# A change to a kernel

A Trainium2 kernel in raw Bass. Each change is traced through the code before it is run; then its result is given, and at the end why.

## The inputs

From the reference program:

~~~python
D_MODEL = 1024
BATCH = 1
SEQ = 256
DEPTH = 2
CTX_LEN = 256
GRID_W = 64
NORM_EPS = 1e-6
POOL_WIDTH = 1024
POOL_WINDOWS = (2, 4, 8, 16)
POOL_GROUP = POOL_WIDTH // len(POOL_WINDOWS)
GLA_HEADS = 4
GLA_DK = 128
GLA_DV = 256
GLA_GATE_RANK = 16
GLA_TAU = 16.0
GLA_CHUNK = 64
MLA_HEADS = 8
MLA_Q_RANK = 384
MLA_KV_RANK = 256
MLA_NOPE = 128
MLA_ROPE = 64
MLA_V = 128
ROPE_BASE = 10000.0
Q_BLOCK = 128
N_BRANCH = 3
BRANCH_WIDTH = 1024
PEER_HEADS = 8
PEER_N_KEYS = 128
PEER_N_EXPERTS = PEER_N_KEYS * PEER_N_KEYS
PEER_TOPK = 16
PEER_QDIM = 256
PEER_HALF = PEER_QDIM // 2
PEER_BLOCK = 128
IN_SPLITS = (POOL_WIDTH, GLA_HEADS * GLA_DK, GLA_HEADS * GLA_DK, GLA_HEADS * GLA_DV, GLA_HEADS * GLA_DV,
             GLA_GATE_RANK, GLA_GATE_RANK, MLA_Q_RANK, MLA_KV_RANK, MLA_ROPE, N_BRANCH * D_MODEL)
IN_COLS = sum(IN_SPLITS)
kernel_name = "hybrid_pool_gla_mla_peer_diffusion_block"
F32 = jnp.float32
_drawn_inputs = setup_inputs
def setup_inputs(seed: int = 0) -> dict:
    key = jax.random.key(seed)
    ks = jax.random.split(key, 32)
    L, D = DEPTH, D_MODEL
    def nrm(k, shape, s):
        return jax.random.normal(k, shape, F32) * s
    return {
        "x": nrm(ks[0], (BATCH, SEQ, D), 1.0),
        "c": nrm(ks[1], (BATCH, D), 1.0),
        "ctx": nrm(ks[2], (BATCH, CTX_LEN, D), 1.0),
        "c_ctx": nrm(ks[3], (D,), 1.0),
        "ada_w": nrm(ks[4], (L, D, 6 * D), 0.5 * D ** -0.5),
        "ada_b": nrm(ks[5], (L, 6 * D), 0.02),
        "norm1_g": 1.0 + nrm(ks[6], (L, D), 0.02),
        "norm2_g": 1.0 + nrm(ks[7], (L, D), 0.02),
        "w_in": nrm(ks[8], (L, D, IN_COLS), D ** -0.5),
        "pool_w": nrm(ks[9], (L, len(POOL_WINDOWS), POOL_GROUP, POOL_GROUP), POOL_GROUP ** -0.5),
        "pool_scale": 1.0 + nrm(ks[10], (L, POOL_WIDTH), 0.1),
        "gla_gate_w": nrm(ks[11], (L, 2, GLA_GATE_RANK, GLA_HEADS * GLA_DK), GLA_GATE_RANK ** -0.5),
        "gla_gate_b": nrm(ks[12], (L, 2, GLA_HEADS * GLA_DK), 0.1),
        "gla_norm_g": 1.0 + nrm(ks[13], (L, GLA_DV), 0.02),
        "mla_q_norm_g": 1.0 + nrm(ks[14], (L, MLA_Q_RANK), 0.02),
        "mla_kv_norm_g": 1.0 + nrm(ks[15], (L, MLA_KV_RANK), 0.02),
        "mla_w_uq": nrm(ks[16], (L, MLA_Q_RANK, MLA_HEADS * (MLA_NOPE + MLA_ROPE)), MLA_Q_RANK ** -0.5),
        "mla_w_ukv": nrm(ks[17], (L, MLA_KV_RANK, MLA_HEADS * (MLA_NOPE + MLA_V)), MLA_KV_RANK ** -0.5),
        "branch_w": nrm(ks[18], (L, N_BRANCH, BRANCH_WIDTH, D), BRANCH_WIDTH ** -0.5),
        "w_out": nrm(ks[19], (L, D, D), D ** -0.5),
        "peer_wq": nrm(ks[20], (L, D, PEER_HEADS * PEER_QDIM), D ** -0.5),
        "peer_keys": nrm(ks[21], (L, 2, PEER_HEADS, PEER_N_KEYS, PEER_HALF), PEER_HALF ** -0.5),
        "peer_u": nrm(ks[22], (L, PEER_N_EXPERTS, D), D ** -0.5),
        "peer_v": nrm(ks[23], (L, PEER_N_EXPERTS, D), 1.0),
        "final_norm_g": 1.0 + nrm(ks[24], (D,), 0.02),
    }
def setup_inputs(seed=0):
    import zlib
    import numpy as np
    out = dict(_drawn_inputs(seed))
    spreads = {}
    factors = {'gla_norm_g': 3.505, 'mla_q_norm_g': 7.115, 'mla_kv_norm_g': 5.375, 'final_norm_g': 2.854}
    for name, (base, spread) in spreads.items():
        noise = np.random.default_rng([zlib.crc32(name.encode()), seed]).standard_normal(out[name].shape)
        drawn = base * np.exp(spread * noise) if base else spread * noise
        out[name] = __import__('jax').numpy.asarray(drawn.astype(out[name].dtype))
    for name, factor in factors.items():
        out[name] = (out[name] * factor).astype(out[name].dtype)
    return out
~~~

## The kernel

This version passes the check below. Parts that the changes do not touch are left out, as marked.

~~~python
from contextlib import ExitStack
import numpy as np
import concourse.bass as bass
from concourse import mybir
F32 = mybir.dt.float32
U32 = mybir.dt.uint32
ALU = mybir.AluOpType
ACT = mybir.ActivationFunctionType
AX_X = mybir.AxisListType.X
P = 128
DEPTH = 2
D = 1024
DC = D // P
T_CTX, T_LAT = 256, 256
T = T_CTX + T_LAT
TILES = T // P
# ... lines 17 to 19 left out
GLA_H, DK, DV, RANK, TAU, CHUNK = 4, 128, 256, 16, 16.0, 64
# ... lines 21 to 27 left out
QUAD = 512
HUGE = 3.0e38
C_TRI, C_ID, C_ONE, C_DUP, C_CS, C_IOTA = 0, 256, 384, 512, 640, 1152
C_N = 1168
V_ADAB, V_N1, V_N2, V_PS, V_QG, V_KVG, V_GLA, V_L = 0, 48, 56, 64, 72, 75, 77, 79
V_FG, V_C, V_CC, V_N = DEPTH * V_L, DEPTH * V_L + DC, DEPTH * V_L + 2 * DC, DEPTH * V_L + 3 * DC
SH1, SC1, G1, SH2, SC2, G2 = range(6)
# ... lines 35 to 37 left out
class Count:
# ... lines 39 to 41 left out
    def mark(self, sem, *keys):
        n = self.total[sem] = self.total.get(sem, 0) + 1
        for k in keys:
            assert k not in self.table, k
            self.table[k] = (sem, n)
        return self.sems[sem], 1
    def at(self, *key):
        if not self.known:
            return next(iter(self.sems.values())), 1
        sem, n = self.known[key]
# ... lines 52 to 57 stand in the diff
    with ctx:
        def sb(name, shape, dt=F32):
            return ctx.enter_context(nc.sbuf_tensor(name, shape, dt))
# ... lines 61 to 63 left out
        const = sb("const", [P, C_N])
        vec = sb("vec", [P, V_N])
        gate_w = sb("gate_w", [RANK + 1, 2, GLA_H * DK])
        W = [sb("weights0", [P, DC * QUAD]), None]
        XT = sb("xT", [P, DC, T])
        HT = sb("hT", [P, DC, T])
        GT = sb("glaT", [P, DC, T])
        BIG = 4 * DC * T
        R = sb("region", [P, DC * T * 2 + BIG + 6144])
        W[1] = R[:, 0:DC * QUAD]
# ... lines 74 to 77 left out
        Atok, Btok, Ctok, Dtok = (x.rearrange("p (t c) -> p t c", t=TILES) for x in rg)
        GTtok = GT[:, :, :].rearrange("p c t -> p (c t)").rearrange("p (t c) -> p t c", t=TILES)
        E = R[:, o0 + BIG:o0 + BIG + 6144]
# ... lines 81 to 87 stand in the diff
        ps = [ctx.enter_context(nc.psum_tensor(f"bank{n}", [P, 512], F32)) for n in range(BANKS)]
        tri = const[:, C_TRI:C_TRI + 256].rearrange("p (d t) -> p d t", d=2)
        ident = const[:, C_ID:C_ID + P]
# ... lines 91 to 95 left out
        def V(off, n, layer=0):
            return vec[:, layer * V_L + off:layer * V_L + off + n]
        def gla_buf(dirn, n):
            return E[:, (dirn * 4 + n) * 512:(dirn * 4 + n + 1) * 512].rearrange("p (h t) -> p h t", h=GLA_H)
        GQ, GK, GD, GA = range(4)
        state = E[:, 4096:6144].rearrange("p (d h v) -> p d h v", d=2, h=GLA_H)
        lr17 = E[0:RANK + 1, 0:1024].rearrange("p (d t) -> p d t", d=2)
        decay = sb("decay", [P, 2, GLA_H, 2])
        qd = E[:, 0:1536].rearrange("p (c t) -> p c t", c=3)
        kvd = E[:, 1536:2560].rearrange("p (c t) -> p c t", c=2)
# ... lines 106 to 111 stand in the diff
        ringslot = [R[:, n * 2 * D:(n + 1) * 2 * D] for n in range(RING)]
        E2 = E[:, SU:6144]
        pos = [0]
# ... lines 115 to 133 left out
        const_landed, x_landed, gatew_landed, stored = (sem(n) for n in (
# ... lines 135 to 159 left out
        def peer_base(layer):
            u = sum(len(tiles(n)) * UNITS for n in range(layer))
            return u, u + layer
        @block.sync
        def _(sp):
            sp.dma_start(const[:], d["const"]).then_inc(const_landed, 16)
            sp.dma_start(vec[:], d["vec"]).then_inc(const_landed, 16)
            sp.dma_start(XT[:], d["xT"].rearrange("(c p) t -> p c t", p=P)).then_inc(x_landed, 16)
            layer_now = -1
            for n, (key, src, last) in enumerate(quads_of):
                if key[0] != layer_now:
                    layer_now = key[0]
                    if layer_now:
                        sp.wait_ge(*at("full", layer_now - 1, "z", 1, TILES - 1))
                    sp.dma_start(gate_w[:], d["gate"][layer_now]).then_inc(gatew_landed, 16)
                if n >= 2:
                    sp.wait_ge(*at("full", *quads_of[n - 2][2]))
                if n >= 2 and n % 2 == 1 and quads_of[n - 2][0][0] != key[0]:
                    u = peer_base(key[0])[0]
                    sp.wait_ge(S["row_used"], u * PTOP + RING)
                k, ncol = src.shape[1], src.shape[2]
                dst = W[n % 2][:, 0:k * ncol].rearrange("p (k c) -> p k c", k=k)
                sp.dma_start(dst, src).then_inc(landed[n % 2], 16)
            sp.wait_ge(*at("final", DC - 1))
            sp.dma_start(d["out"].rearrange("(c p) t -> p c t", p=P), HT[:, :, T_CTX:T]).then_inc(stored, 16)
            sp.wait_ge(stored, 16)
        @block.tensor
        def _(pe):
            cur = {}
            def quad(key, src):
                n = len(quad_log)
                quad_log.append([key, src, None])
                pe.wait_ge(landed[n % 2], 16 * (n // 2 + 1))
                cur["q"] = n
                return W[n % 2][:, 0:src.shape[1] * src.shape[2]].rearrange("p (k c) -> p k c", k=src.shape[1])
            def job(*key):
                n = len(bank_log)
                bank_log.append(key)
                if n >= BANKS:
                    pe.wait_ge(*at("evicted", *bank_log[n - BANKS]))
                if cur.get("q") is not None:
                    quad_log[cur["q"]][2] = key
                return ps[n % BANKS]
            def full(ins, *key):
                ins.then_inc(*mark("psum_full", ("full",) + key))
            def rows(ap):
                return ap.rearrange("(k p) c -> p k c", p=P)
            def mm(out, lhsT, rhs, first, last, **kw):
                return nc.tensor.matmul(out, lhsT, rhs, start=first, stop=last, **kw)
            def square_sums(name, i, n):
                b = job(i, name)
                for c in range(n):
# ... lines 212 to 214 left out
                    keys = [("sqmm", i, name, c)] + ([("full", i, name)] if c == n - 1 else [])
                    x.then_inc(*mark("psum_full", *keys))
            def project(i, name, w, chunks, src, nk, r, c0=0):
                for c, (off, m) in enumerate(chunks):
                    b = job(i, name, c0 + c)
                    for k in range(nk):
                        x = mm(b[0:m, r], w[:, k, off:off + m], src[:, k, r], k == 0, k == nk - 1)
                    full(x, i, name, c0 + c)
            def project_tokens(i, name, q, w, src, nk, tl):
                for t in tl:
                    b = job(i, name, q, t)
# ... lines 226 to 231 stand in the diff
            pe.wait_ge(x_landed, 16)
            for i in range(DEPTH):
                r, tl, st = rng(i), tiles(i), streams(i)
# ... lines 235 to 254 stand in the diff
                        for t in tl:
                            pe.wait_ge(*at("evicted", i, "p", c // 4, t))
                    b = job(i, "diff", c)
                    for s in st:
                        for k in range(2):
# ... lines 260 to 265 stand in the diff
                    if c % 2 == 0:
                        for k in range(2):
                            pe.wait_ge(*at("evicted", i, "diff", 2 * g + k))
                    b = job(i, "pool", c)
# ... lines 270 to 281 stand in the diff
                    for t in range(TILES):
                        b = job(i, "z", dd, t)
                        x = mm(b[:, :], lr17[:, dd, tok(t)], gate_w[:, dd, :], True, True)
                        full(x, i, "z", dd, t)
# ... lines 286 to 294 stand in the diff
                    dd, t = units[n]
                    pe.wait_ge(*at("gate", i, dd, t))
                    b = job(i, "b", n)
                    for h in range(GLA_H):
                        x = mm(b[:, h * P:h * P + P], Dtok_gate(dd, t)[:, h * P:h * P + P], tri[:, dd, :], True, True)
                    full(x, i, "b", n)
                def Dtok_gate(dd, t):
                    return rg[3][:, (dd * TILES + t) * 512:(dd * TILES + t + 1) * 512]
                def intra(n):
                    dd, t = units[n]
# ... lines 305 to 315 left out
                def outputs(n):
# ... lines 317 to 326 left out
                    for m, cc in enumerate(order):
                        half = slice(cc * CHUNK, cc * CHUNK + CHUNK)
                        if out:
# ... lines 330 to 335 left out
                            for h in range(GLA_H):
                                x = mm(ob[h // 2][half, (h % 2) * DV:(h % 2) * DV + DV], gla_buf(dd, GQ)[:, h, half],
                                       state[:, dd, h, :], False, m == 1, skip_group_check=True)
                                if m == 1 and h % 2:
                                    full(x, i, "o", n, h // 2)
                        for g in range(2):
                            b = job(i, "s", n, m, g)
                            for h in (2 * g, 2 * g + 1):
                                x = mm(b[:, (h % 2) * DV:(h % 2) * DV + DV], gla_buf(dd, GD)[half, h, :],
                                       Btok[half, t, h * DV:h * DV + DV], True, True)
                            full(x, i, "s", n, m, g)
                for q in range(2):
                    for t in range(TILES):
                        pe.wait_ge(*at("evicted", i, "v", q, t))
                cumulate(0)
# ... lines 351 to 360 stand in the diff
                        b = job(i, "glat", t, g)
                        for c in range(4):
                            x = nc.tensor.transpose(b[:, c * P:c * P + P], Ctok[:, t, (g * 4 + c) * P:(g * 4 + c) * P + P],
                                                    ident)
                        full(x, i, "glat", t, g)
                w = quad((i, "qk"), rows(d["w_qk"][i]))
                project(i, "qd", w, four[:3], HT, DC, r)
                project(i, "kr", w, four[3:], HT, DC, ALLT)
                w = quad((i, "kv"), rows(d["w_kv"][i]))
                project(i, "kvd", w, four[:2], HT, DC, ALLT)
                cur["q"] = None
# ... lines 372 to 392 left out
                au = att_units(i)
                def scores(n):
                    t, h = au[n]
                    nk = (2 if t < 2 else 4) * P
                    if t == au[0][0]:
                        for name in ("qn", "qr", "kn"):
                            pe.wait_ge(*at("evicted", i, name, h))
                    b = job(i, "sc", n)
                    mm(b[:, 0:nk], A[:, h, tok(t)], C[:, h, 0:nk], True, False)
                    x = mm(b[:, 0:nk], B[:, h, tok(t)], krope[:, 0:nk], False, True)
                    full(x, i, "sc", n)
                def turn(n):
                    t, h = au[n]
# ... lines 406 to 412 stand in the diff
                    nk = 2 if t < 2 else 4
                    pe.wait_ge(*at("evicted", i, "pt", n))
                    b = job(i, "ao", n)
                    for k in range(nk):
                        x = mm(b[:, 0:P], Dtok[:, k, h * MV:h * MV + MV], probT[:, n % 2, k, :], k == 0, k == nk - 1)
                    full(x, i, "ao", n)
                pe.wait_ge(*at("evicted", i, "krd"))
                for q in range(2):
                    for t in range(TILES):
                        pe.wait_ge(*at("evicted", i, "vv", q, t))
                scores(0)
                for n in range(len(au) + 1):
                    if n + 1 < len(au):
                        scores(n + 1)
                    if n < len(au):
                        turn(n)
                    if n >= 1:
                        weigh(n - 1)
                for cq in range(2):
                    for br, src in enumerate((PT, GT, A)):
                        w = quad((i, "gz", cq, br), rows(win[:, 4832 + br * D + cq * QUAD:4832 + br * D + (cq + 1) * QUAD]))
                        project(i, "gz%d" % br, w, four, HT, DC, r, 4 * cq)
                        w = quad((i, "bw", cq, br), rows(d["branch_w"][i, br][:, cq * QUAD:(cq + 1) * QUAD]))
                        if cq == 0 and br == 0:
                            for c in range(DC):
                                pe.wait_ge(*at("evicted", i, "pool", c))
                        if cq == 0 and br == 1:
                            for t in tl:
                                for g in range(2):
                                    pe.wait_ge(*at("evicted", i, "glat", t, g))
# ... lines 443 to 448 stand in the diff
                        pe.wait_ge(*at("evicted", i, "bw2", c))
                    project(i, "y", w, four, B, DC, r, 4 * q)
                cur["q"] = None
                square_sums("norm2", i, DC)
                pe.wait_ge(*at("h", i, "norm2", DC - 1))
                for q in range(4):
                    w = quad((i, "wq", q), rows(d["peer_wq"][i][:, q * QUAD:(q + 1) * QUAD]))
                    project(i, "pq", w, four, HT, DC, r, 4 * q)
                cur["q"] = None
# ... lines 458 to 499 left out
        def bank(eng, *key):
            eng.wait_ge(*at("full", *key))
            return ps[bank_no.get(key, 0)]
        ACT_EV = "evicted_by_act"
        DVE_EV = "evicted_by_dve"
        @block.scalar
        def _(act):
            def copy_out(out, b, *key, scale=None):
                x = nc.scalar.activation(out, b, ACT.Copy, scale=1.0 if scale is None else scale)
                x.then_inc(*mark(ACT_EV, ("evicted",) + key))
# ... lines 510 to 519 left out
            def shift(name, i, sh):
                for c in range(DC):
                    act.wait_ge(*at("scaled", i, name, c))
                    for s in streams(i):
                        x = nc.scalar.activation(HT[:, c, span(s)], HT[:, c, span(s)], ACT.Identity,
                                                 bias=mods[:, i, sh * DC + c, s:s + 1])
# ... lines 526 to 534 stand in the diff
                if i:
                    act.wait_ge(*at("x2", i - 1, DC - 1))
                rn = ALLT if i else r
# ... lines 538 to 544 left out
                for c in range(DC):
                    act.wait_ge(*at("scaled", i, "norm1", c))
                    for s in range(2):
                        x = nc.scalar.activation(HT[:, c, span(s)], HT[:, c, span(s)], ACT.Identity,
                                                 bias=mods[:, i, SH1 * DC + c, s:s + 1])
                    x.then_inc(*mark("act_step", ("h", i, "norm1", c)))
                for q in range(2):
                    for t in tl:
# ... lines 553 to 567 stand in the diff
                        if n >= 3:
                            act.wait_ge(*at("gate", i, (n - 3) // TILES, (n - 3) % TILES))
                        b = bank(act, i, "z", dd, t)
# ... lines 571 to 577 left out
                            *mark("act_step", ("softplus", i, n)))
                for q in range(2):
                    for t in range(TILES):
# ... lines 581 to 591 stand in the diff
                    if n >= 2:
                        act.wait_ge(*at("full", i, "s", n - 2, 1, 1))
                        if units[n - 2][1] in tl:
                            act.wait_ge(*at("full", i, "o", n - 2, 1))
# ... lines 596 to 613 left out
                for t in tl:
# ... lines 615 to 622 left out
                    nc.scalar.activation(small[:, 8:12], small[:, 4:8], ACT.Sqrt, bias=eps, scale=1.0 / DV).then_inc(
# ... lines 624 to 661 left out
                au = att_units(i)
                def expo(n):
                    t, h = au[n]
                    nk = (2 if t < 2 else 4) * P
                    act.wait_ge(*at("negmax", i, n))
                    if n >= 2:
                        act.wait_ge(*at("full", i, "pt", n - 2))
                    b = ps[bank_no.get((i, "sc", n), 0)]
                    nc.scalar.activation(prob[:, n % 2, 0:nk], b[:, 0:nk], ACT.Exp, bias=small[:, 16 + n % 2:17 + n % 2],
                                         scale=ATT_SCALE, accum_out=small[:, 20 + n % 2:21 + n % 2]).then_inc(
                        *mark(ACT_EV, ("evicted", i, "sc", n)))
                def turned(n):
                    t, h = au[n]
                    nk = 2 if t < 2 else 4
                    b = bank(act, i, "pt", n)
                    if n >= 2:
                        act.wait_ge(*at("full", i, "ao", n - 2))
                    copy_out(probT[:, n % 2, 0:nk, :], b[:, 0:nk * P].rearrange("p (k t) -> p k t", k=nk), i, "pt", n)
                expo(0)
                for n in range(len(au)):
                    if n + 1 < len(au):
# ... lines 683 to 685 left out
                for cq in range(2):
                    for br in range(3):
                        for c in range(4):
                            b = bank(act, i, "gz%d" % br, cq * 4 + c)
                            if m >= 8:
                                pm = m - 8
                                act.wait_ge(*at("gated", i, pm))
# ... lines 693 to 698 stand in the diff
                shift("norm2", i, SH2)
                for s in range(1, SETS, 2):
                    b = bank(act, i, "pq", s)
                    copy_out(pqT[:, s, r], b[:, r], i, "pq", s)
                for t in tl:
                    b = bank(act, i, "ht", t, 1)
                    copy_out(GTtok[:, t, 512:1024], b[:, :], i, "ht", t, 1)
                for lt, t in enumerate(tl):
                    for g in range(1, 4, 2):
                        b = bank(act, i, "ks", t, g)
                        copy_out(R[:, S0 + lt * UNITS * SU + g * 512:S0 + lt * UNITS * SU + g * 512 + 512], b[:, :],
# ... lines 710 to 737 left out
            act.wait_ge(*at("x2", DEPTH - 1, DC - 1))
            squares("normf", DEPTH - 1, DC, XT, rng(DEPTH - 1))
            root("normf", DEPTH - 1, D, rng(DEPTH - 1))
        @block.vector
        def _(dve):
            v = nc.vector
            def copy_out(out, b, *key):
                v.tensor_copy(out, b).then_inc(*mark(DVE_EV, ("evicted",) + key))
            def inverse(name, i, r):
                dve.wait_ge(*at("evicted", i, name))
# ... lines 748 to 770 stand in the diff
                            x = v.scalar_tensor_tensor(out=HT[:, c, span(s)], in0=XT[:, c, span(s)],
                                                       scalar=amod[:, i, m, c, s:s + 1], in1=scr[:, 2, span(s)],
                                                       op0=ALU.mult, op1=ALU.mult)
                        x.then_inc(*mark("dve_step", ("scaled", i, name, c)))
                inverse("norm1", i, ALLT)
                scale_rows("norm1", 0, range(2))
                for q in range(2):
                    for t in tl:
# ... lines 779 to 795 stand in the diff
                        dve.wait_ge(*at("softplus", i, n))
                        b = ps[bank_no.get((i, "z", dd, t), 0)]
                        v.scalar_tensor_tensor(out=rg[3][:, n * 512:(n + 1) * 512], in0=b[:, :], scalar=0.0,
                                               in1=scr[:, n % 3, :], op0=ALU.min, op1=ALU.subtract).then_inc(
                            *mark(DVE_EV, ("evicted", i, "z", dd, t), ("gate", i, dd, t)))
                for q in range(2):
# ... lines 802 to 807 stand in the diff
                dve.wait_ge(*at("evicted", i, "q", GLA_H - 1))
                dve.wait_ge(*at("evicted", i, "k", GLA_H - 1))
                def scale_keys(n):
                    dd, t = units[n]
                    if n >= 2:
                        dve.wait_ge(*at("full", i, "s", n - 2, 1, 1))
# ... lines 814 to 818 left out
                    v.tensor_copy(flat[:, :, 0:CHUNK], blocks[:, :, last:last + 1].to_broadcast([P, 8, CHUNK])).then_inc(
                        *mark("dve_step", ("blast", i, n)))
                    dve.wait_ge(*at("blast", i, n))
                    v.tensor_tensor(flat, flat, blocks, ALU.subtract).then_inc(*mark("dve_step", ("bdiff", i, n)))
# ... lines 823 to 826 left out
                    if t in tl:
                        v.tensor_tensor(gla_buf(dd, GQ), gla_buf(dd, GQ), A[:, 0:4, tok(t)], ALU.mult)
                        v.tensor_tensor(gla_buf(dd, GK), gla_buf(dd, GK), A[:, 4:8, tok(t)], ALU.mult).then_inc(
                            *mark("dve_step", ("gla_ke", i, n)))
                    dve.wait_ge(*at("ekd", i, n))
                    v.tensor_tensor(gla_buf(dd, GD), gla_buf(dd, GD), A[:, 4:8, tok(t)], ALU.mult).then_inc(
                        *mark("dve_step", ("gla_kd", i, n)))
                def mask(n):
# ... lines 835 to 839 left out
                    v.tensor_scalar(ga, b[:, :].rearrange("p (h t) -> p h t", h=GLA_H), HUGE, -HUGE, ALU.min,
                                    ALU.max).then_inc(*mark(DVE_EV, ("evicted", i, "att", n)))
                    dve.wait_ge(*at("evicted", i, "att", n))
                    v.tensor_tensor(ga, ga, tri[:, dd, :].unsqueeze(1).to_broadcast([P, GLA_H, P]), ALU.mult).then_inc(
                        *mark("dve_step", ("gla_att", i, n)))
                seen = set()
                def carry(n):
                    dd, t = units[n]
                    order = (0, 1) if dd == 0 else (1, 0)
                    for m, cc in enumerate(order):
# ... lines 850 to 855 left out
                        for g in range(2):
# ... lines 857 to 862 left out
                            x.then_inc(*mark(DVE_EV, ("evicted", i, "s", n, m, g)))
                    if t in tl:
                        for g in range(2):
                            b = bank(dve, i, "o", n, g)
                            o = GTtok[:, t, g * 512:g * 512 + 512]
                            keys = [("evicted", i, "o", n, g)]
                            if t in seen:
# ... lines 870 to 873 left out
                                v.tensor_tensor(o, o, b[:, :], ALU.add).then_inc(*mark(DVE_EV, *keys))
                            else:
                                if g:
                                    keys.append(("o_first", i, t))
                                v.tensor_copy(o, b[:, :]).then_inc(*mark(DVE_EV, *keys))
# ... lines 879 to 887 left out
                for t in tl:
                    dve.wait_ge(*at("gsqrt", i, t))
                    v.reciprocal(small[:, 12:16], small[:, 8:12]).then_inc(*mark("dve_step", ("grec", i, t)))
# ... lines 891 to 897 left out
                    x.then_inc(*mark("dve_step", ("gla_fin", i, t)))
                b = bank(dve, i, "kr", 0)
                v.tensor_tensor(krope, b[:, :], cs, ALU.mult).then_inc(*mark(DVE_EV, ("evicted", i, "kr", 0)))
                inverse("qn_", i, r)
                for c in range(3):
                    v.scalar_tensor_tensor(out=qd[:, c, r], in0=qd[:, c, r], scalar=V(V_QG + c, 1, i), in1=scr[:, 2, r],
                                           op0=ALU.mult, op1=ALU.mult).then_inc(*mark("dve_step", ("qn", i, c)))
                inverse("kvn", i, ALLT)
                for c in range(2):
                    v.scalar_tensor_tensor(out=kvd[:, c, :], in0=kvd[:, c, :], scalar=V(V_KVG + c, 1, i), in1=scr[:, 2, :],
                                           op0=ALU.mult, op1=ALU.mult).then_inc(*mark("dve_step", ("kvn_", i, c)))
                for h in range(MLA_H):
                    b = bank(dve, i, "qr", h)
                    v.tensor_tensor(B[:, h, r], b[:, r], cs[:, r], ALU.mult).then_inc(
# ... lines 912 to 919 left out
                au = att_units(i)
                def maxima(n):
                    t, h = au[n]
                    nk = (2 if t < 2 else 4) * P
                    b = bank(dve, i, "sc", n)
                    v.tensor_reduce(small[:, 18 + n % 2:19 + n % 2], b[:, 0:nk], AX_X, ALU.max).then_inc(
                        *mark("dve_step", ("max", i, n)))
                    dve.wait_ge(*at("max", i, n))
                    if n >= 2:
                        dve.wait_ge(*at("evicted", i, "sc", n - 2))
                    v.tensor_scalar(small[:, 16 + n % 2:17 + n % 2], small[:, 18 + n % 2:19 + n % 2], -ATT_SCALE, None,
                                    ALU.mult).then_inc(*mark("dve_step", ("negmax", i, n)))
                def normal(n):
                    t, h = au[n]
                    nk = (2 if t < 2 else 4) * P
                    dve.wait_ge(*at("evicted", i, "sc", n))
# ... lines 936 to 942 stand in the diff
                    b = bank(dve, i, "ao", n)
                    copy_out(A[:, h, tok(t)], b[:, 0:P], i, "ao", n)
                maxima(0)
                for n in range(len(au) + 1):
                    if n + 1 < len(au):
                        maxima(n + 1)
                    if n < len(au):
                        normal(n)
                    if n >= 1:
                        att_out(n - 1)
                m = 0
                tmp = rg[3]
                for cq in range(2):
                    for br in range(3):
                        for c in range(4):
                            b = bank(dve, i, "bw%d" % br, cq * 4 + c)
                            dve.wait_ge(*at("evicted", i, "gz%d" % br, cq * 4 + c))
                            o = B[:, cq * 4 + c, r]
                            if br == 0:
                                v.tensor_tensor(o, C[:, m % 8, r], b[:, r], ALU.mult).then_inc(
                                    *mark(DVE_EV, ("gated", i, m), ("evicted", i, "bw0", cq * 4 + c)))
                            else:
                                tt = tmp[:, (m % 2) * 512 + r.start:(m % 2) * 512 + r.stop]
                                v.tensor_tensor(tt, C[:, m % 8, r], b[:, r], ALU.mult).then_inc(
                                    *mark(DVE_EV, ("gated", i, m)))
                                dve.wait_ge(*at("gated", i, m))
# ... lines 969 to 974 stand in the diff
                        x = v.scalar_tensor_tensor(out=XT[:, c, span(s)], in0=b[:, span(s)],
                                                   scalar=mods[:, i, G1 * DC + c, s:s + 1], in1=XT[:, c, span(s)],
                                                   op0=ALU.mult, op1=ALU.add)
# ... lines 978 to 983 stand in the diff
                    copy_out(pqT[:, s, r], b[:, r], i, "pq", s)
                for t in tl:
                    b = bank(dve, i, "ht", t, 0)
                    copy_out(GTtok[:, t, 0:512], b[:, :], i, "ht", t, 0)
                for lt, t in enumerate(tl):
                    for g in range(0, 4, 2):
                        b = bank(dve, i, "ks", t, g)
                        copy_out(R[:, S0 + lt * UNITS * SU + g * 512:S0 + lt * UNITS * SU + g * 512 + 512], b[:, :],
                                 i, "ks", t, g)
                pad = S0 + len(tl) * UNITS * SU
                v.memset(R[:, pad:pad + SU], 0.0).then_inc(*mark("dve_step", ("pad", i)))
# ... lines 995 to 997 left out
                def choose(sc0, base, q, qv, par, ahead):
# ... lines 999 to 1053 left out
                    v.tensor_tensor(eid[:, par, :], eidf, chosen[:, PTOP:2 * PTOP], ALU.add).then_inc(S["eids_ready"], 1)
                    return n[0]
                def weights(base, qv, par):
# ... lines 1057 to 1059 left out
                    v.tensor_scalar(wts[:, par, :], expd[:, par, :], rec[:, 0:1], None, ALU.mult).then_inc(
# ... lines 1061 to 1074 left out
                for lt, t in enumerate(tl):
# ... lines 1076 to 1092 left out
                    for g in range(2):
# ... lines 1094 to 1100 left out
                        keys = [("evicted", i, "yt", t, g)]
                        if g and t == tl[-1]:
                            keys.append(("x2", i, DC - 1))
                        x.then_inc(*mark(DVE_EV, *keys))
# ... lines 1105 to 1107 left out
            for c in range(DC):
                v.scalar_tensor_tensor(out=HT[:, c, r], in0=XT[:, c, r], scalar=vec[:, V_FG + c:V_FG + c + 1],
                                       in1=scr[:, 2, r], op0=ALU.mult, op1=ALU.mult).then_inc(
                    *mark("dve_step", ("final", c)))
        @block.gpsimd
        def _(pool):
            for i in range(DEPTH):
                tl = tiles(i)
                u0, q0 = peer_base(i)
                pool.wait_ge(*at("full", i, "ks", TILES - 1, 3))
# ... lines 1118 to 1207 left out
~~~

## The check

Each version is built for the chip and then run in the instruction-level simulator with its race detector on. The run must end, and the outputs must be finite and agree with the reference within bounds. A version can fail by a data race, a semaphore race, a deadlock, NaN or inf, wrong values, a read of memory that it has not written, or a refusal by the build. The simulator fills memory that was never written with NaN and refuses most reads of bytes that still belong to an earlier tile. The race detector takes semaphore waits and drains, with what follows from them, as order. Queue order serves between TensorE's matmuls and transposes, except in the row-tile case below; on another engine it does not order a compute instruction's write after an earlier compute instruction's read, whatever the distance. It also counts as data races, when nothing orders them, two engines on one PSUM bank and 32-partition quadrant, reads included; two matmuls from different row tiles of one tiling mode into one bank and quadrant; and two Pool instructions in which different Q7 cores both read or both write the same 16 partitions, the cores being counted from each operand's start partition. A wait on an engine's compute instruction covers its earlier compute instructions. Most reads of SBUF or PSUM bytes last written under another tensor's name are refused, padding included.

## Change 1, to the kernel above

~~~diff
--- before.py
+++ after.py
@@ -52,6 +52,15 @@
         return self.sems[sem], n
 def tokens(layer):
     return (0, T) if layer < DEPTH - 1 else (T_CTX, T)
+MOD_FIRST = [(0, q) for q in range(4)]
+MOD_LATER = [(0, q) for q in range(4, 12)] + [(n, q) for n in range(1, DEPTH) for q in range(12)]
+MOD_PLACES = ("p", "diff", "pool", "q", "k", "v", "r", "r2", "merge00", "merge01", "merge02", "merge10", "merge11",
+              "merge12")
+def mod_share(place):
+    n = MOD_PLACES.index(place)
+    if n < 8:
+        return MOD_LATER[n:n + 1]
+    return MOD_LATER[8 + 2 * (n - 8):8 + 2 * (n - 7)]
 def build(nc, d, cnt, banks_of, quads_of):
     mark, at = cnt.mark, cnt.at
     ctx = ExitStack()
@@ -81,7 +90,8 @@
         scr = sb("scratch", [P, 3, T])
         mods = sb("mods", [P, DEPTH, 48, 2])
         amod = sb("amod", [P, DEPTH, 2, DC, 2])
-        cT = sb("cT", [P, DC, 2])
+        cT = sb("cT", [P, DC, 32])
+        modrow = sb("modrow", [P, P])
         small = sb("small", [P, 64])
         zeros = sb("zeros", [P, P])
         eps = small[:, 0:1]
@@ -106,6 +116,7 @@
         krope = E[:, 2560:3072]
         prob = E[:, 3072:4096].rearrange("p (n t) -> p n t", n=2)
         probT = E[:, 4096:5120].rearrange("p (n k t) -> p n k t", n=2, k=4)
+        over_sum = E[:, 5120:5376].rearrange("p (n t) -> p n t", n=2)
         pqT = R[:, o0:o0 + 2 * DC * T].rearrange("p (s t) -> p s t", s=SETS)
         S0 = o0 + 2 * DC * T
         SU = 2 * PK
@@ -226,6 +237,21 @@
                     for k in range(nk):
                         x = mm(b[:, :], src[:, k, tok(t)], w[:, k, :], k == 0, k == nk - 1)
                     full(x, i, name, q, t)
+            def modulate(n, q):
+                w = quad((n, "mod", q), rows(d["ada_w"][n][:, q * QUAD:(q + 1) * QUAD]))
+                b = job(n, "modr", q)
+                for k in range(DC):
+                    for c in range(4):
+                        x = mm(b[32 * c:32 * c + 32, 0:P], cT[:, k, :], w[:, k, c * P:c * P + P], k == 0, k == DC - 1)
+                full(x, n, "modr", q)
+                cur["q"] = None
+                pe.wait_ge(*at("evicted", n, "modr", q))
+                b = job(n, "mod", q)
+                full(nc.tensor.transpose(b[:, 0:P], modrow[:, :], ident), n, "mod", q)
+            def beside(i, place):
+                if i == 0:
+                    for n, q in mod_share(place):
+                        modulate(n, q)
             four = [(n * P, P) for n in range(4)]
             ALLT = slice(0, T)
             pe.wait_ge(const_landed, 32)
@@ -235,20 +261,15 @@
                 win = d["w_in"][i]
                 if i == 0:
                     pe.wait_ge(*at("cT"))
-                for q in range(12):
-                    w = quad((i, "mod", q), rows(d["ada_w"][i][:, q * QUAD:(q + 1) * QUAD]))
-                    b = job(i, "mod", q)
-                    for c in range(4):
-                        for k in range(DC):
-                            x = mm(b[:, 2 * c:2 * c + 2], w[:, k, c * P:c * P + P], cT[:, k, :], k == 0, k == DC - 1)
-                    full(x, i, "mod", q)
-                cur["q"] = None
+                    for n, q in MOD_FIRST:
+                        modulate(n, q)
                 square_sums("norm1", i, DC)
                 for q in range(2):
                     w = quad((i, "p", q), rows(win[:, q * QUAD:(q + 1) * QUAD]))
                     if q == 0:
                         pe.wait_ge(*at("h", i, "norm1", DC - 1))
                     project_tokens(i, "p", q, w, HT, DC, tl)
+                beside(i, "p")
                 w = quad((i, "band"), d["band"].rearrange("p (k c) -> p k c", k=8))
                 for c in range(DC):
                     if c in (0, 4):
@@ -260,6 +281,7 @@
                             x = mm(b[:, span(s)], Atok[:, s * 2 + k, c * P:c * P + P], w[:, (c // 2) * 2 + k, :],
                                    k == 0, k == 1)
                     full(x, i, "diff", c)
+                beside(i, "diff")
                 w = quad((i, "pool"), d["pool_w"][i].rearrange("g (k p) c -> p (g k) c", p=P))
                 for c in range(DC):
                     g = c // 2
@@ -270,12 +292,15 @@
                     for k in range(2):
                         x = mm(b[:, r], w[:, g * 2 + k, (c % 2) * P:(c % 2) * P + P], B[:, 2 * g + k, r], k == 0, k == 1)
                     full(x, i, "pool", c)
+                beside(i, "pool")
                 w = quad((i, "lr"), rows(d["w_lr"][i]))
                 project(i, "lr", w, [(0, RANK), (RANK, RANK)], HT, DC, ALLT)
                 w = quad((i, "q"), rows(win[:, 1024:1536]))
                 project(i, "q", w, four, HT, DC, r)
+                beside(i, "q")
                 w = quad((i, "k"), rows(win[:, 1536:2048]))
                 project(i, "k", w, four, HT, DC, ALLT)
+                beside(i, "k")
                 pe.wait_ge(gatew_landed, 16 * (i + 1))
                 for dd in range(2):
                     pe.wait_ge(*at("evicted", i, "lr", dd))
@@ -286,9 +311,12 @@
                 for q in range(2):
                     w = quad((i, "v", q), rows(win[:, 2048 + q * QUAD:2048 + (q + 1) * QUAD]))
                     project_tokens(i, "v", q, w, HT, DC, range(TILES))
+                beside(i, "v")
                 for q in range(2):
                     w = quad((i, "r", q), rows(win[:, 3072 + q * QUAD:3072 + (q + 1) * QUAD]))
                     project_tokens(i, "r", q, w, HT, DC, tl)
+                beside(i, "r")
+                beside(i, "r2")
                 cur["q"] = None
                 units = gla_units(i)
                 def cumulate(n):
@@ -351,10 +379,10 @@
                 for n in range(len(units) + 1):
                     if n < len(units):
                         intra(n)
+                    if n + 1 < len(units):
+                        cumulate(n + 1)
                     if n >= 1:
                         outputs(n - 1)
-                    if n + 1 < len(units):
-                        cumulate(n + 1)
                 for t in tl:
                     pe.wait_ge(*at("gla_fin", i, t))
                     for g in range(2):
@@ -406,7 +434,7 @@
                     pe.wait_ge(*at("prob", i, n))
                     b = job(i, "pt", n)
                     for k in range(2 if t < 2 else 4):
-                        x = nc.tensor.transpose(b[:, k * P:k * P + P], prob[:, n % 2, k * P:k * P + P], ident)
+                        x = mm(b[:, k * P:k * P + P], prob[:, n % 2, k * P:k * P + P], over_sum[:, n % 2, :], True, True)
                     full(x, i, "pt", n)
                 def weigh(n):
                     t, h = au[n]
@@ -443,6 +471,7 @@
                         if cq == 0 and br == 2:
                             pe.wait_ge(*at("evicted", i, "ao", len(au) - 1))
                         project(i, "bw%d" % br, w, four, src, DC, r, 4 * cq)
+                        beside(i, "merge%d%d" % (cq, br))
                 for q in range(2):
                     w = quad((i, "wo", q), rows(d["w_out"][i][:, q * QUAD:(q + 1) * QUAD]))
                     for c in range(DC):
@@ -526,9 +555,19 @@
                     x.then_inc(*mark("act_step", ("h", i, name, c)))
             act.wait_ge(const_landed, 32)
             act.wait_ge(*at("eps"))
+            act.wait_ge(*at("cT0"))
             nc.scalar.activation(cT[:, :, 1], vec[:, V_C:V_C + DC], ACT.Silu)
             nc.scalar.activation(cT[:, :, 0], vec[:, V_CC:V_CC + DC], ACT.Silu).then_inc(*mark("act_step", ("cT",)))
             act.wait_ge(x_landed, 16)
+            def row_out(n, q):
+                b = bank(act, n, "modr", q)
+                copy_out(modrow[:, :], b[:, 0:P], n, "modr", q)
+            def beside(i, place):
+                if i == 0:
+                    for n, q in mod_share(place):
+                        row_out(n, q)
+            for n, q in MOD_FIRST:
+                row_out(n, q)
             for i in range(DEPTH):
                 r, tl, st = rng(i), tiles(i), streams(i)
                 ALLT = slice(0, T)
@@ -553,15 +592,20 @@
                         if t % 2:
                             b = bank(act, i, "p", q, t)
                             copy_out(Atok[:, t, q * QUAD:(q + 1) * QUAD], b[:, :], i, "p", q, t)
+                beside(i, "p")
                 for c in range(1, DC, 2):
                     b = bank(act, i, "diff", c)
                     copy_out(B[:, c, r], b[:, r], i, "diff", c)
+                beside(i, "diff")
                 for c in range(DC):
                     b = bank(act, i, "pool", c)
                     copy_out(PT[:, c, r], b[:, r], i, "pool", c, scale=V(V_PS + c, 1, i))
+                beside(i, "pool")
                 for h in range(GLA_H):
                     b = bank(act, i, "q", h)
                     copy_out(A[:, h, r], b[:, r], i, "q", h, scale=float(DK) ** -0.5)
+                beside(i, "q")
+                beside(i, "k")
                 for dd in range(2):
                     for t in range(TILES):
                         n = dd * TILES + t
@@ -581,11 +625,14 @@
                         if t % 2:
                             b = bank(act, i, "v", q, t)
                             copy_out(Btok[:, t, q * QUAD:(q + 1) * QUAD], b[:, :], i, "v", q, t)
+                beside(i, "v")
                 for q in range(2):
                     for t in tl:
                         b = bank(act, i, "r", q, t)
                         nc.scalar.activation(Ctok[:, t, q * QUAD:(q + 1) * QUAD], b[:, :], ACT.Silu).then_inc(
                             *mark(ACT_EV, ("evicted", i, "r", q, t)))
+                beside(i, "r")
+                beside(i, "r2")
                 units = gla_units(i)
                 def decays(n):
                     dd, t = units[n]
@@ -693,6 +740,7 @@
                             nc.scalar.activation(C[:, m % 8, r], b[:, r], ACT.Sigmoid).then_inc(
                                 *mark(ACT_EV, ("evicted", i, "gz%d" % br, cq * 4 + c)))
                             m += 1
+                        beside(i, "merge%d%d" % (cq, br))
                 act.wait_ge(*at("x1", i, DC - 1))
                 squares("norm2", i, DC, XT, r)
                 root("norm2", i, D, r)
@@ -748,23 +796,32 @@
                 v.reciprocal(scr[:, 2, r], scr[:, 2, r]).then_inc(*mark("dve_step", ("rstd", i, name)))
                 dve.wait_ge(*at("rstd", i, name))
             v.memset(eps, EPS).then_inc(*mark("dve_step", ("eps",)))
+            v.memset(cT[:, :, :], 0.0).then_inc(*mark("dve_step", ("cT0",)))
             v.memset(zeros[:, :], 0.0).then_inc(*mark("dve_step", ("zeros",)))
             dve.wait_ge(const_landed, 32)
             dve.wait_ge(x_landed, 16)
+            def mod_out(n, q):
+                b = bank(dve, n, "mod", q)
+                v.tensor_tensor(mods[:, n, q * 4:q * 4 + 4, :],
+                                b[:, 0:P].rearrange("p (c s) -> p c s", s=32)[:, :, 0:2],
+                                V(V_ADAB + q * 4, 4, n).unsqueeze(2).to_broadcast([P, 4, 2]), ALU.add).then_inc(
+                    *mark(DVE_EV, ("evicted", n, "mod", q)))
+                for m, (sc, vg) in enumerate(((SC1, V_N1), (SC2, V_N2))):
+                    if q == 2 * sc + 1:
+                        dve.wait_ge(*at("evicted", n, "mod", q))
+                        v.scalar_tensor_tensor(out=amod[:, n, m, :, :], in0=mods[:, n, sc * DC:sc * DC + DC, :], scalar=1.0,
+                                               in1=V(vg, DC, n).unsqueeze(2).to_broadcast([P, DC, 2]),
+                                               op0=ALU.add, op1=ALU.mult).then_inc(*mark("dve_step", ("amod", n, m)))
+            def beside(i, place):
+                if i == 0:
+                    for n, q in mod_share(place):
+                        mod_out(n, q)
+            for n, q in MOD_FIRST:
+                mod_out(n, q)
             for i in range(DEPTH):
                 r, tl, st = rng(i), tiles(i), streams(i)
                 ALLT = slice(0, T)
-                for q in range(12):
-                    b = bank(dve, i, "mod", q)
-                    v.tensor_tensor(mods[:, i, q * 4:q * 4 + 4, :], b[:, 0:8].rearrange("p (c s) -> p c s", s=2),
-                                    V(V_ADAB + q * 4, 4, i).unsqueeze(2).to_broadcast([P, 4, 2]), ALU.add).then_inc(
-                        *mark(DVE_EV, ("evicted", i, "mod", q)))
-                dve.wait_ge(*at("evicted", i, "mod", 11))
-                for m, (sc, vg) in enumerate(((SC1, V_N1), (SC2, V_N2))):
-                    v.scalar_tensor_tensor(out=amod[:, i, m, :, :], in0=mods[:, i, sc * DC:sc * DC + DC, :], scalar=1.0,
-                                           in1=V(vg, DC, i).unsqueeze(2).to_broadcast([P, DC, 2]),
-                                           op0=ALU.add, op1=ALU.mult).then_inc(*mark("dve_step", ("amod", i, m)))
-                dve.wait_ge(*at("amod", i, 1))
+                dve.wait_ge(*at("amod", i, 0))
                 def scale_rows(name, m, sts):
                     for c in range(DC):
                         for s in sts:
@@ -779,17 +836,22 @@
                         if t % 2 == 0:
                             b = bank(dve, i, "p", q, t)
                             copy_out(Atok[:, t, q * QUAD:(q + 1) * QUAD], b[:, :], i, "p", q, t)
+                beside(i, "p")
                 for c in range(0, DC, 2):
                     b = bank(dve, i, "diff", c)
                     copy_out(B[:, c, r], b[:, r], i, "diff", c)
+                beside(i, "diff")
+                beside(i, "pool")
                 v.memset(lr17, 1.0).then_inc(*mark("dve_step", ("lr1", i)))
                 dve.wait_ge(*at("lr1", i))
                 for dd in range(2):
                     b = bank(dve, i, "lr", dd)
                     copy_out(lr17[0:RANK, dd, :], b[0:RANK, :], i, "lr", dd)
+                beside(i, "q")
                 for h in range(GLA_H):
                     b = bank(dve, i, "k", h)
                     copy_out(A[:, 4 + h, :], b[:, :], i, "k", h)
+                beside(i, "k")
                 for dd in range(2):
                     for t in range(TILES):
                         n = dd * TILES + t
@@ -802,6 +864,9 @@
                     for t in range(0, TILES, 2):
                         b = bank(dve, i, "v", q, t)
                         copy_out(Btok[:, t, q * QUAD:(q + 1) * QUAD], b[:, :], i, "v", q, t)
+                beside(i, "v")
+                beside(i, "r")
+                beside(i, "r2")
                 units = gla_units(i)
                 for dd in range(2):
                     v.memset(state[:, dd, :, :], 0.0).then_inc(*mark("dve_step", ("state0", i, dd)))
@@ -936,7 +1001,9 @@
                     v.reciprocal(small[:, 22 + n % 2:23 + n % 2], small[:, 20 + n % 2:21 + n % 2]).then_inc(
                         *mark("dve_step", ("psum", i, n)))
                     dve.wait_ge(*at("psum", i, n))
-                    v.tensor_scalar(prob[:, n % 2, 0:nk], prob[:, n % 2, 0:nk], small[:, 22 + n % 2:23 + n % 2], None,
+                    if n >= 2:
+                        dve.wait_ge(*at("full", i, "pt", n - 2))
+                    v.tensor_scalar(over_sum[:, n % 2, :], ident, small[:, 22 + n % 2:23 + n % 2], None,
                                     ALU.mult).then_inc(*mark("dve_step", ("prob", i, n)))
                 def att_out(n):
                     t, h = au[n]
@@ -969,6 +1036,8 @@
                                 v.tensor_tensor(o, o, tt, ALU.add).then_inc(
                                     *mark(DVE_EV, ("evicted", i, "bw%d" % br, cq * 4 + c)))
                             m += 1
+                        beside(i, "merge%d%d" % (cq, br))
+                dve.wait_ge(*at("evicted", *((DEPTH - 1, "mod", 11) if i == 0 else (i, "mod", 11))))
                 for c in range(DC):
                     b = bank(dve, i, "y", c)
                     for s in st:
@@ -978,6 +1047,7 @@
                     x.then_inc(*mark(DVE_EV, ("evicted", i, "y", c), ("x1", i, c)))
                 dve.wait_ge(*at("x1", i, DC - 1))
                 inverse("norm2", i, r)
+                dve.wait_ge(*at("amod", i, 1))
                 scale_rows("norm2", 1, st)
                 for s in range(0, SETS, 2):
                     b = bank(dve, i, "pq", s)
~~~

### Trace

1. Hunks in order:
 - `MOD_FIRST`, `MOD_LATER`, `mod_share`: a schedule for the 24 modulation quads.
 - `cT` grows to [P, DC, 32]; new `modrow` [P, P].
 - `over_sum` = E columns 5120:5376.
 - PE `modulate` and `beside`: weights slot W[n % 2], banks "modr" and "mod", `psum_full`.
 - PE prologue: `MOD_FIRST` replaces 12 quads per layer; `beside` calls follow p, diff, pool, q, k, v, r and each merge.
 - `cumulate(n + 1)` moves ahead of `outputs(n - 1)`.
 - `turn`: a matmul with `over_sum` replaces the transpose.
 - ACT: wait on `cT0`, `row_out`, `beside`.
 - DVE: memset of `cT`, `mod_out`, `beside`, `over_sum` write, moved `amod` waits.
 - No hunk touches `@block.sync`.

2. The schedule by hand. `MOD_LATER` is (0,4)..(0,11), then (1,0)..(1,11). Place "p" (index 0) gets (0,4), and "r2" (index 7) gets (0,11). "merge00" (index 8) gets `MOD_LATER[8:10]` = (1,0),(1,1); "merge12" (index 13) gets [18:20] = (1,10),(1,11). All 24 are covered once. Twelve layer-1 quads are thus issued inside layer 0's loop, with key `(n, "mod", q)` whose first element is 1.

3. Is `modulate` legal and right? `mm(b[32 * c:32 * c + 32, 0:P], cT[:, k, :], w[:, k, c * P:c * P + P], ...)` has K = 128, M = 32, N = 128, with output start partitions 0, 32, 64, 96. Each c has its own column tile and quadrant. The Trainium skill's PSUM page says `first_mm` clears a bank only on the quadrants written, so the four interleaved groups keep their sums. All share one row tile. The output row 32c+s, column p, is transposed to column 32c+s, and `[:, :, 0:2]` with s=32 takes the two streams. The values are right.

4. Is every byte of `cT` and `modrow` written first? DVE clears `cT` and marks `cT0`; ACT waits on it, then writes columns 0 and 1; PE waits on `cT`. `row_out` copies all 128 rows of b[:, 0:P], all written by the four column tiles. PE waits on `evicted modr` before the transpose. Closed.

5. Can `row_out` overwrite `modrow` under the previous transpose? ACT waits for the next `full modr`, a later count of `psum_full` than the preceding `full mod`. MATMULs complete in program order by the TensorE page, so the transpose has finished. Closed.

6. Does an engine meet the evictions in another order than PE? PE: p, beside p, diff, beside diff, pool, beside pool, lr, q, beside q, k, beside k, z. ACT: odd p, beside p, odd diff, beside diff, pool, beside pool, q, beside q, beside k, z. DVE: even p, beside p, even diff, beside diff, beside pool, lr, beside q, k, beside k, z. These are consistent; v, r and r2 likewise. `amod` m=0 is made at q == 3, inside `MOD_FIRST`; m=1 at q == 9, in place "v". No cycle here.

7. `cumulate(n + 1)` before `outputs(n - 1)`: between b(n+1) and b(n+2) stand two "o", four "s", one "att" and one "kdt" job, as before the move. ACT's `decays` wait on `full s n-2`, which for unit n+1 is s(n-1). PE issues that without waiting on b(n+1), so no cycle shows in printed lines. Parts of `intra` and `decays` are left out.

8. `over_sum`: out[key, q] = prob[q, key] / sum[q], the normalised transpose. DVE waits on `evicted sc n` and, for n >= 2, on `full pt n-2` before rewriting its slot; PE waits on `prob n`. E 5120:5376 lies after `probT` (4096:5120). The old occupant, `state`, is used only in the GLA part, finished before. Closed.

9. How does the unchanged SP loop treat the layer-1 keys of step 2? It reads `quads_of` in PE's order. Around merge00 the sequence is (0,"gz",0,0), (0,"bw",0,0), (1,"mod",0), (1,"mod",1), (0,"gz",0,1), and so on. At (1,"mod",0), `if key[0] != layer_now` fires: SP waits on `full 0 z 1 3`, which is already past, and loads gate[1] into `gate_w`. PE's layer-0 reads are done, so this first reload is ordered.

10. Next line: `if n >= 2 and n % 2 == 1 and quads_of[n - 2][0][0] != key[0]`. Part of layer 0's quads is left out, so the parity of n is not known. If (1,"mod",0) has odd n, its n-2 is (0,"gz",0,0), layer 0. If it is even, (1,"mod",1) is odd and its n-2 is (0,"bw",0,0), again layer 0. One of the pair takes the branch under either parity.

11. The branch waits `sp.wait_ge(S["row_used"], u * PTOP + RING)` with `u = peer_base(1)[0]` = len(tiles(0)) * UNITS = 4 * UNITS. That value stands for layer 0's whole expert gather having used its rows in the ring, which shares R with W[1]. The increments of `row_used` are left out, but the Pool engine's layer-0 part begins with `pool.wait_ge(*at("full", i, "ks", TILES - 1, 3))`.

12. Can that gather run while SP is blocked? "ks" follows the query projections "pq", whose weights are the (0,"wq",q) quads. SP issues those after all the merges and "wo", behind the blocked entry. PE meanwhile needs the blocked quad: `pe.wait_ge(landed[n % 2], 16 * (n // 2 + 1))` in `modulate(1, 0)` or `modulate(1, 1)`. PE therefore never reaches "wo", `square_sums("norm2")` or "wq"; DVE stops on `full 1 mod`, ACT on `full 1 modr`, Pool on "ks". The cycle is SP on `row_used`, Pool on PE, PE on SP. It closes on every schedule.

13. Remaining fault behind it: at (0,"gz",0,1) `layer_now` returns to 0 and gate[0] is loaded again with no wait on the gate[1] transfer, and `gatew_landed` counts more than PE's 16 * (i + 1). The DMA page says DMAs on one queue are not ordered, so this would be a race on `gate_w`. SP issues it only after the entry blocked in step 10, so it is never reached.

14. Weighing: the arithmetic, the new buffers and their hand-overs close. The certain fault is the `row_used` wait met in merge00 of layer 0; the `gate_w` reload ranks behind it. The forecast is a run that stops with SP, PE, ACT, DVE and Pool all waiting.

Verdict before the run: it deadlocks (chance of passing: 3 in 100).

### Result

The version deadlocked.

~~~text
DeadlockException: Deadlock detected!
simulate(): machine quiescent with 15 timeline(s) still parked — deadlock:
  Core 0: PL waits for PE, PE waits for SP, SP waits for PL.
  The program has branches, so an instruction said to be still to come may never run.
  Core 0: PL is stuck at I-14306 (EventSemaphore): psum_full (Sem106) is 318 and must be >
~~~

## Trying a fix

Steps 10 to 12 found it: "PL waits for PE, PE waits for SP, SP waits for PL" is that `row_used` cycle. PL's `psum_full` stands at 318, its target cut off. The same slip reloads `gate_w` (step 13). Modulation quads must count as layer 0, where `beside` issues them.

~~~diff
--- before.py
+++ after.py
@@ -178,7 +178,8 @@
             sp.dma_start(XT[:], d["xT"].rearrange("(c p) t -> p c t", p=P)).then_inc(x_landed, 16)
             layer_now = -1
+            used_in = [0 if entry[0][1] == "mod" else entry[0][0] for entry in quads_of]
             for n, (key, src, last) in enumerate(quads_of):
-                if key[0] != layer_now:
-                    layer_now = key[0]
+                if used_in[n] != layer_now:
+                    layer_now = used_in[n]
                     if layer_now:
                         sp.wait_ge(*at("full", layer_now - 1, "z", 1, TILES - 1))
@@ -186,5 +187,5 @@
                 if n >= 2:
                     sp.wait_ge(*at("full", *quads_of[n - 2][2]))
-                if n >= 2 and n % 2 == 1 and quads_of[n - 2][0][0] != key[0]:
+                if n >= 2 and n % 2 == 1 and used_in[n - 2] != used_in[n]:
                     u = peer_base(key[0])[0]
                     sp.wait_ge(S["row_used"], u * PTOP + RING)
~~~

`used_in` changes only at (1,"p",0), so SP loads `gate_w` twice and meets one `row_used` wait, at the first odd quad of layer 1, when the layer-0 gather no longer needs SP. The slot handover through `quads_of[n - 2][2]` is unchanged. What remains is a second fault in attention, the later merges or layer 1, hidden until now by the stop; the printed waits there appear to close. Chance of passing: 86 in 100.

The patched version passed the check.

The run confirms that with the two hunks together every wait ends and the outputs are within bounds; neither hunk ran alone, and the patched version was not run on a chip. The patch cures the fault and gives up no part of the change: one `row_used` wait still guards `W[1]` at the passage to layer 1. The key that `modulate` hands to `quad` might carry the issuing layer instead, but that was not run. That the layer-0 gather then no longer needs SP rests partly on left-out lines.

## Why change 1 failed

The deciding rule comes from the code: a wait on a count that depends on the waiter's own later DMAs never ends. In the earlier passing kernel the first layer-1 key came only after all of layer 0's quads, so the layer number in a key was a sound sign of progress, and the DMAs that the gather depended on stood ahead of the wait. A chip would hang too.

The trace in hindsight. The forecast of a deadlock was right. Steps 9 to 12 decided it. Steps 7, 11 and 12 lean partly on left-out lines (`intra`, the `row_used` increments, the place of "ks"); the message settles that SP waits for Pool, and step 10 covers both parities, so the hidden quad count does not matter. Step 13's second fault, the reload of `gate_w` at (0,"gz",0,1), was never run: the patched version removes it together with the first, since `used_in` stays 0 through the merges. In the patched version the whole program ran and its outputs were compared, so the reordering of step 7 and the values of steps 3 and 8 passed the check as well.

To carry over. When a change moves work of a later layer into an earlier one, check each unchanged loop that infers progress from the layer number in a key, and see whether its wait depends on work queued behind that entry.
